# A change to a kernel

A Trainium2 kernel in raw Bass for eight cores. Each change is traced through the code before it is run; then its result is given, and at the end why.

## The inputs

From the reference program:

~~~python
D_MODEL = 1024
BATCH = 16
SEQ = 2048
DEPTH = 1
HEAD_DIM = 64
ROPE_DIM = HEAD_DIM // 4
ROPE_THETA = 500000.0
Q_BLOCK = 128
NSA_HEADS = 8
NSA_GROUPS = 2
NSA_HPG = NSA_HEADS // NSA_GROUPS
CMP_LEN = 32
CMP_STRIDE = 16
CMP_HIDDEN = 256
SLC_LEN = 64
SLC_TOPK = 8
WINDOW = 512
FORCE_BONUS = 1.0e4
DIFF_HEADS = 4
DIFF_V_DIM = 2 * HEAD_DIM
FFN_HIDDEN = ((8 * D_MODEL // 3 + 255) // 256) * 256
DEEPNORM_ALPHA = (2 * DEPTH) ** 0.25
DEEPNORM_BETA = (8 * DEPTH) ** -0.25
NEG = -1.0e30
LN_EPS = 1e-5
RMS_EPS = 1e-5
NSA_Q = NSA_HEADS * HEAD_DIM
NSA_KV = NSA_GROUPS * HEAD_DIM
DIFF_QK = DIFF_HEADS * 2 * HEAD_DIM
DIFF_V = DIFF_HEADS * DIFF_V_DIM
IN_WIDTHS = (NSA_Q, NSA_KV, NSA_KV, NSA_KV, NSA_KV, NSA_KV, NSA_KV, 3 * NSA_HEADS,
             DIFF_QK, DIFF_QK, DIFF_V, 2 * D_MODEL)
IN_IS_VALUE = (False, False, True, False, True, False, True, False, False, False, True, False)
def setup_inputs(seed: int = 0) -> dict:
    key = jax.random.key(seed)
    ks = jax.random.split(key, 20)
    D = D_MODEL
    beta = DEEPNORM_BETA
    def nrm(k, shape, scale):
        return jax.random.normal(k, shape, jnp.float32) * scale
    x = nrm(ks[0], (BATCH, SEQ, D), 1.0)
    in_keys = jax.random.split(ks[1], len(IN_WIDTHS))
    w_in = jnp.concatenate(
        [nrm(kk, (DEPTH, D, w), D ** -0.5 * (beta if is_v else 1.0))
         for kk, w, is_v in zip(in_keys, IN_WIDTHS, IN_IS_VALUE)], axis=-1)
    cmp_pe = nrm(ks[2], (DEPTH, 2, CMP_LEN, HEAD_DIM), 0.1)
    cmp_w1 = nrm(ks[3], (DEPTH, 2, CMP_LEN * HEAD_DIM, CMP_HIDDEN), (CMP_LEN * HEAD_DIM) ** -0.5)
    cmp_b1 = nrm(ks[4], (DEPTH, 2, CMP_HIDDEN), 0.01)
    cmp_w2 = nrm(ks[5], (DEPTH, 2, CMP_HIDDEN, HEAD_DIM), CMP_HIDDEN ** -0.5)
    diff_lambda = nrm(ks[6], (DEPTH, 4, HEAD_DIM), 0.1)
    diff_norm_g = 1.0 + nrm(ks[7], (DEPTH, DIFF_V_DIM), 0.01)
    w_branch_a = nrm(ks[8], (DEPTH, NSA_Q, D), NSA_Q ** -0.5 * beta)
    w_branch_b = nrm(ks[9], (DEPTH, DIFF_V, D), DIFF_V ** -0.5 * beta)
    w_o = nrm(ks[10], (DEPTH, D, D), D ** -0.5 * beta)
    ln1_g = 1.0 + nrm(ks[11], (DEPTH, D), 0.01)
    ln1_b = nrm(ks[12], (DEPTH, D), 0.01)
    w_gate_up = nrm(ks[13], (DEPTH, D, 2 * FFN_HIDDEN), D ** -0.5 * beta)
    w_down = nrm(ks[14], (DEPTH, FFN_HIDDEN, D), FFN_HIDDEN ** -0.5 * beta)
    ln2_g = 1.0 + nrm(ks[15], (DEPTH, D), 0.01)
    ln2_b = nrm(ks[16], (DEPTH, D), 0.01)
    return {"x": x, "w_in": w_in, "cmp_pe": cmp_pe, "cmp_w1": cmp_w1, "cmp_b1": cmp_b1,
            "cmp_w2": cmp_w2, "diff_lambda": diff_lambda, "diff_norm_g": diff_norm_g,
            "w_branch_a": w_branch_a, "w_branch_b": w_branch_b, "w_o": w_o,
            "ln1_g": ln1_g, "ln1_b": ln1_b, "w_gate_up": w_gate_up, "w_down": w_down,
            "ln2_g": ln2_g, "ln2_b": ln2_b}
~~~

## The kernel

This version passes the check below. Parts that the changes do not touch are left out, as marked.

~~~python
import itertools
import math
from contextlib import ExitStack
import numpy as np
import concourse.bass as bass
import concourse.mybir as mybir
from concourse.bass_utils import run_bass_kernel_spmd
F32 = mybir.dt.float32
BF16 = mybir.dt.bfloat16
AF = mybir.ActivationFunctionType
ALU = mybir.AluOpType
AX = mybir.AxisListType
SEQ = 2048
DM = 1024
NTT = 16
NQ = 4
NSEQ = 2
NCORES = 8
BIG = -30000.0
ALPHA = 2.0 ** 0.25
LAMBDA_INIT = 0.8 - 0.6 * math.exp(0.0)
LN_EPS = 1e-5
RMS_EPS = 1e-5
FFN_H = 2816
NHC = 22
OFF = {}
# ... lines 27 to 31 left out
def _rotary(bases):
    bases = list(bases)
    return [b + 8 * r + i for r in range(2) for b in bases for i in range(8)]
def _kmajor(w):
    K, N = w.shape
    return np.ascontiguousarray(w.reshape(K // 128, 128, N).transpose(1, 0, 2))
# ... lines 38 to 56 left out
    out["wo"] = _kmajor(np.asarray(inp["w_o"], np.float32)[0])
    wgu = np.asarray(inp["w_gate_up"], np.float32)[0]
    g = wgu[:, :FFN_H].reshape(DM, NHC, 128)
    u = wgu[:, FFN_H:].reshape(DM, NHC, 128)
    gu = np.concatenate([g, u], axis=2).reshape(DM, NHC * 256)
    out["wgu"] = _kmajor(gu)
    out["wdn"] = _kmajor(np.asarray(inp["w_down"], np.float32)[0])
    w1 = np.asarray(inp["cmp_w1"], np.float32)[0]
    w1r = w1.reshape(2, 16, 128, 2, 128).transpose(0, 3, 2, 1, 4)
    out["w1"] = np.ascontiguousarray(w1r.reshape(4, 128, 16, 128))
    w2 = np.asarray(inp["cmp_w2"], np.float32)[0]
    w2k = np.concatenate([w2[0], w2[0]], axis=1)
    out["w2k"] = _kmajor(w2k)
    out["w2v"] = _kmajor(w2[1])
    b1 = np.asarray(inp["cmp_b1"], np.float32)[0]
    out["b1"] = np.ascontiguousarray(b1.reshape(2, 2, 128).transpose(2, 0, 1).reshape(128, 4))
    pe = np.asarray(inp["cmp_pe"], np.float32)[0]
    pet = pe.reshape(2, 2, 8, 2, 64).transpose(3, 4, 0, 2, 1)
    out["pet"] = np.ascontiguousarray(pet.reshape(128, 32))
    dl = np.asarray(inp["diff_lambda"], np.float32)[0].reshape(1, 256)
    out["dl"] = np.ascontiguousarray(np.broadcast_to(dl, (128, 256)))
    out["ng"] = np.ascontiguousarray(np.asarray(inp["diff_norm_g"], np.float32)[0].reshape(128, 1))
    for n in ("ln1_g", "ln1_b", "ln2_g", "ln2_b"):
        v = np.asarray(inp[n], np.float32)[0].reshape(1, DM)
        out[n] = np.ascontiguousarray(np.broadcast_to(v, (128, DM)))
    out.update(make_consts())
    return out
_CONSTS = None
def make_consts():
    global _CONSTS
    if _CONSTS is not None:
        return _CONSTS
    c = {}
    c["ident"] = np.eye(128, dtype=np.float32)
    c["ones"] = np.ones((128, 128), np.float32)
    half = 8
    inv = (500000.0 ** (-(np.arange(half, dtype=np.float32) * 2.0 / 16.0))).astype(np.float32)
    ang = np.arange(SEQ, dtype=np.float32)[:, None] * inv[None, :]
    cos = np.cos(ang).astype(np.float32).T
    sin = np.sin(ang).astype(np.float32).T
    rc = np.tile(cos, (16, 1))
    rs = np.concatenate([np.tile(sin, (8, 1)), -np.tile(sin, (8, 1))])
    c["ropec"] = rc
    c["ropes"] = rs
    k = np.arange(128)[:, None]
    q = np.arange(128)[None, :]
    tri = np.zeros((128, 256), np.float32)
    tri[:, 0:128] = np.where(k <= q, 0.0, BIG)
    tri[:, 128:256] = np.where(q < k, 0.0, BIG)
    c["tri"] = tri
    e = np.zeros((32, SEQ), np.float32)
    e[np.arange(SEQ) // 64, np.arange(SEQ)] = 1.0
    c["efull"] = e
    ov = np.zeros((128, 33), np.float32)
    cs = np.arange(127)[:, None] * 16
    ss = np.arange(32)[None, :] * 64
    ovl = np.clip(np.minimum(cs + 32, ss + 64) - np.maximum(cs, ss), 0, None).astype(np.float32) / 32.0
    ov[:127, :32] = ovl
    ov[:127, 32] = 1.0
    c["ovaug"] = ov
    valid = np.zeros((128, 16, 32), np.float32)
    addc = np.zeros((128, 16, 32), np.float32)
    for n in range(16):
        tt = n * 128 + np.arange(128)
        tb = (tt // 64)[:, None]
        j = np.arange(32)[None, :]
        v = j <= tb
        f = (j == 0) | (j == tb) | (j == tb - 1)
        valid[:, n, :] = v
        addc[:, n, :] = np.where(v, np.where(f, 1.0e4, 0.0), -1.0)
    c["selvalid"] = valid.reshape(128, 512)
    c["seladdc"] = addc.reshape(128, 512)
    _CONSTS = c
    return c
IN_SHAPES = {
    "x": [NSEQ * SEQ, DM],
    "wn": [128, 8, 10 * 128], "wnv": [128, 8, 280],
    "wd": [128, 8, 10 * 128], "wdv": [128, 8, 512], "wgm": [128, 8, 2048],
    "wa": [128, 4, 1024], "wb": [128, 4, 1024], "wo": [128, 8, 1024],
    "wgu": [128, 8, NHC * 256], "wdn": [128, NHC, 1024],
    "w1": [4, 128, 16, 128], "w2k": [128, 2, 128], "w2v": [128, 2, 64], "b1": [128, 4], "pet": [128, 32],
    "dl": [128, 256], "ng": [128, 1],
    "ln1_g": [128, DM], "ln1_b": [128, DM], "ln2_g": [128, DM], "ln2_b": [128, DM],
    "ident": [128, 128], "ones": [128, 128], "ropec": [128, SEQ], "ropes": [128, SEQ], "tri": [128, 256],
    "efull": [32, SEQ], "ovaug": [128, 33], "selvalid": [128, 512],
    "seladdc": [128, 512],
}
KB = 1024
BASE = 16512
SHARED = {
    "npp": "proj projV cmp1 cmp2", "nap": "nqk npv selT yT",
    "dpp": "dproj dprojV", "dap": "dqk dpv dyT gate", "mgp": "gm0 gm1 bra brb", "wop": "wo hpose",
    "ffp": "ffg ffu dn", "npa": "un_a gt xh sgm",
    "daa": "dexp gth", "dap_p": "dmask dsa dsd gfix", "lnp": "lnr lng_p", "mga": "sg0 sg1", "woa": "hbf h1T lnsq lnx",
    "npv": "un_v nrot hb x2 gT", "nav": "nsm cev wev sev nsel maskv ybf ya",
    "dpa": "dun_a vd_a", "dpv": "dun_v drot vd_v", "dav": "dsm dfree dss dy yb", "mgv": "mt0 mt1 mtd", "lnv": "zt lnstat lnh z2 AT",
    "xf0": "xf0 xz0", "xf1": "xf1 xz1", "xf2": "xf2 xz2", "w0": "wbuf0 dwbuf0", "w1": "wbuf1 dwbuf1",
    "w2": "wbuf2 dwbuf2", "w3": "wbuf3 dwbuf3",
    "ln_g": "lng flng", "ln_b": "lnb flnb",
}
SEM_OF = {signal: sem for sem, signals in SHARED.items() for signal in signals.split()}
class Marks:
    def __init__(self, nc, es, known):
        self.nc, self.es, self.known = nc, es, known
        self.sems, self.count, self.values = {}, {}, {}
    def sem(self, signal):
        name = SEM_OF.get(signal, signal)
        if name not in self.sems:
            self.sems[name] = self.es.enter_context(self.nc.semaphore("s_" + name))
            self.count[name] = 0
        return self.sems[name]
    def tick(self, name, point, by=1):
        sem, of = self.sem(name), SEM_OF.get(name, name)
        self.count[of] += by
        self.values[name, point] = self.count[of]
        return sem, by
    def land(self, name, point):
        return self.tick(name, point, 16)
    def at(self, name, point):
        return self.sem(name), self.known.get((name, point), 1)
def build_nc():
    first = bass.Bass("TRN2", target_bir_lowering=False)
    with ExitStack() as es:
        known = emit(first, es, {})
    nc = bass.Bass("TRN2", target_bir_lowering=False)
    with ExitStack() as es:
        emit(nc, es, known)
    return nc
UNITS = [(kind, j, tg) for kind, j in [("r", 0), ("r", 1), ("c", 0), ("c", 1)] + [("q", j) for j in range(4)]
         + [("k", 0), ("k", 1)] for tg in range(4)]
FREED = {"r": ("un_v",), "q": ("un_v",), "c": ("un_v", "un_a"), "k": ("un_v", "un_a")}
NPT = 6
def head_before(k1):
    s, g, Q, hh = k1
    n = (g * NQ + Q) * 4 + hh - 1
    return s, n // 16, n // 4 % 4, n % 4
def nsa_steps(s):
    units = [(s, g, Q) for g in range(2) for Q in range(NQ)]
    out = []
    def head_banks(u, hh):
        Q = u[2]
        d = [(4 * Q + o, 128 * o, 512, "causal") for o in range(4)]
        p = [(4 * Q - 4 + o, 0, 128 * (o + 1), "old") for o in range(4)]
        if Q == 0:
            return [[("win", d[0])], [("win", d[1]), ("win", d[3])], [("win", d[2]), ("sel", d[2])],
                    [("sel", d[1]), ("sel", d[3])], [("sel", d[0])]]
        banks = [[("win", d[0])], [("win", d[1]), ("win", d[3])], [("win", d[2]), ("win", p[1])],
                 [("win", p[2]), ("win", p[0])], [("win", p[3])]]
        banks += [[("sel", (kb, 0, 512, None))] for kb in range(4 * Q)]
        return banks + [[("sel", d[0])], [("sel", d[1]), ("sel", d[3])], [("sel", d[2])]]
    def add(segs, **more):
        out.append({"segs": segs, "width": max(x[7] + x[6] - x[5] for x in segs),
                    "masked": any(x[8] for x in segs), "unit_starts": False, "selT": None, "yT": [], **more})
    def cmp_step(u, hh):
        add([("cmp", u[1], u[2], hh, 0, 0, 512, 0, "cmp", True, True)])
    for hh in range(4):
        cmp_step(units[0], hh)
    for i, u in enumerate(units):
        base = []
        for hh in range(4):
            banks = head_banks(u, hh)
            left = {kind: sum(x[0] == kind for bank in banks for x in bank) for kind in ("win", "sel")}
            full = dict(left)
            for j in range(0, len(banks), 2):
                segs = []
                for jj, bank in enumerate(banks[j:j + 2]):
                    off = 512 * jj
                    for kind, (kb, c0, c1, mask) in bank:
                        segs.append((kind, u[1], u[2], hh, kb, c0, c1, off, mask, left[kind] == full[kind],
                                     left[kind] == 1))
                        left[kind] -= 1
                        off += c1 - c0
                base.append((hh, j + 2 >= len(banks), segs))
        for j, (hh, last, segs) in enumerate(base):
            add(segs, unit=u, unit_starts=j == 0 and u[2] > 0)
            if j < 4 and i + 1 < len(units):
                cmp_step(units[i + 1], j)
        n0 = len(out) - len(base) - (4 if i + 1 < len(units) else 0)
        if i + 1 < len(units) and units[i + 1][2]:
            out[n0 + 12]["selT"] = units[i + 1]
        ends = [n for n in range(n0, len(out)) for x in out[n]["segs"] if x[0] == "sel" and x[10]]
        out[ends[1] + 3]["yT"].append((u, 0))
        if i:
            out[n0 + 2]["yT"].append((units[i - 1], 1))
    for n, st in enumerate(out):
        st["key"] = (s, n)
    return out
FF_HEAD = [(0, 0), (1, 0), (0, 1), (1, 1), (0, 2), (1, 2), (2, 0), (2, 1), (2, 2), (0, 3), (1, 3), (2, 3)]
FF_AFTER = [8, 9, 12, 13, 16, 17]
EARLY = [(3, 0), (3, 1), (0, 0), (0, 1), (1, 0), (1, 1), (2, 0), (2, 1)]
def ff_tile(half, m):
    if half:
        return m // 4, m % 4, m % 3
    jj, tg = FF_HEAD[m] if m < len(FF_HEAD) else (m // 4, m % 4)
    return jj, tg, 2 if m < 4 else (m + 1) % 3
def ff_last(half, jj):
    return FF_HEAD.index((jj, 3)) if half == 0 and jj < 3 else 4 * jj + 3
NDT = 6
def diff_steps(s):
    out = []
    ends = []
    for H in range(4):
        for Q in range(NQ):
            d = [(4 * Q + o, 128 * o) for o in range(4)]
            every = [[(kb, 0, 0, False)] for kb in range(4 * Q)]
            every += [[(*d[0], 0, True)], [(*d[1], 0, True), (*d[3], 384, True)], [(*d[2], 0, True)]]
            for i, segs in enumerate(every):
                out.append({"segs": segs, "H": H, "Q": Q, "f": H * NQ + Q, "first": i == 0, "last": i == len(every) - 1,
                            "masked": segs[0][3], "width": max(off + 512 - c0 for kb, c0, off, m in segs),
                            "rms": None, "level": None})
            ends.append(len(out) - 1)
    for f, m in enumerate(ends[:-1]):
        out[m + 8]["rms"] = f
        out[m + 6]["level"] = f
    todo, u, before = list(enumerate(ends[:-1])), 0, None
    for n, st in enumerate(out):
        if n % 3 == 0:
            slot = None
            if todo and n >= todo[0][1] + 8:
                slot = "turn", todo.pop(0)[0]
            elif u < 32:
                slot, u = ("gate", u), u + 1
            if slot:
                held, before = before, slot
        st["slot"], st["held"], st["part"] = slot, held, n % 3
    assert u == 32 and not todo
    return out
def emit(nc, es, known):
    M = Marks(nc, es, known)
    tick, land, at = M.tick, M.land, M.at
    D = {n: nc.dram_tensor(n, shp, F32, kind="ExternalInput").ap() for n, shp in IN_SHAPES.items()}
    out_d = nc.dram_tensor("out", [NSEQ * SEQ, DM], F32, kind="ExternalOutput").ap()
    pe, act, dve, pool, sp = nc.tensor, nc.scalar, nc.vector, nc.gpsimd, nc.sync
    where = {}
    def region(name, lo, hi):
        where[name] = [BASE + int(lo * KB), BASE + int(hi * KB)]
    def place(reg, name, shape, dt):
        n = 4 if dt == F32 else 2
        for d_ in shape[1:]:
            n *= d_
        off = (where[reg][0] + 63) // 64 * 64
        assert off + n <= where[reg][1], (name, off + n - where[reg][1])
        where[reg][0] = off + n
        return nc.alloc_sbuf_tensor_at(name, shape, dt, offset=off, align_bytes=64).ap()
    ps = es.enter_context(nc.psum_tensor("ps", [128, 8, 512], F32))
    def pb(i):
        return ps[:, i, :]
    def pbf(i):
        return ps[:, i, :].bitcast(BF16)
    region("const", 0, 4)
    ident = place("const", "ident", [128, 128], BF16)
    ones = place("const", "ones", [128, 128], BF16)
    tri = place("const", "tri", [128, 256], BF16)
    tiny_c = place("const", "tiny_c", [128, 1], F32)
    zero_c = place("const", "zero_c", [128, 1], F32)
    mhalf = place("const", "mhalf", [128, 4], F32)
    neglam = place("const", "neglam", [128, 1], F32)
    gcol = place("const", "gcol", [128, 1], F32)
    region("lam", 140, 144)
    dl = place("lam", "dl", [128, 256], F32)
    ng = place("lam", "ng", [128, 1], F32)
    dltmp = place("lam", "dltmp", [128, 128], F32)
    s12 = place("lam", "s12", [128, 2], F32)
    e12 = place("lam", "e12", [128, 2], F32)
    region("xT", 4, 36)
    xT = place("xT", "xT", [128, 8, SEQ], BF16)
    region("x0", 88, 100)
    region("x1", 195, 199)
    xb = [place("x1", f"xb{i}", [128, DM], BF16) for i in range(2)]
    xf = [place("x0", f"xf{i}", [128, DM], F32) for i in range(3)]
    region("y", 36, 68)
    YA = place("y", "YA", [128, 4, SEQ], BF16)
    YB = place("y", "YB", [128, 4, SEQ], BF16)
    region("nsa", 68, 144)
    Tq = [place("nsa", f"Tq{h}", [128, SEQ], BF16) for h in range(8)]
    QU = [place("nsa", f"QU{j}", [128, SEQ], BF16) for j in range(4)]
    KE = [place("nsa", f"KE{g}", [128, SEQ], BF16) for g in range(2)]
    KW = [place("nsa", f"KW{g}", [128, SEQ], BF16) for g in range(2)]
    VSW = place("nsa", "VSW", [128, NTT, 4, 66], BF16)
    GT = place("nsa", "GT", [128, NTT, 24], F32)
    kcmpL = [place("nsa", f"kcmpL{g}", [128, 128], BF16) for g in range(2)]
    kcmpH = [place("nsa", f"kcmpH{g}", [128, 128], BF16) for g in range(2)]
    VC = [place("nsa", f"VC{g}", [128, 98], BF16) for g in range(2)]
    region("rope", 175, 191)
    ropec = place("rope", "ropec", [128, SEQ], F32)
    ropes = place("rope", "ropes", [128, SEQ], F32)
    region("wbuf", 199, 207.5)
    wbuf = [place("wbuf", f"wbuf{i}", [128, 8, 128], BF16) for i in range(4)]
    region("np0", 36, 68)
    region("np1", 144, 170.5)
    w1h = [place("np0", f"w1h{i}", [128, 16, 128], BF16) for i in range(4)]
    Rr = [place("np0", f"Rr{i}", [128, SEQ], BF16) for i in range(2)]
    tmpA = [place("np0", f"tmpA{i}", [128, 512], F32) for i in range(2)]
    tmpB = [place("np0", f"tmpB{i}", [128, 512], F32) for i in range(2)]
    KC2 = [place("np1", f"KC2{i}", [128, 2, 8, 130], BF16) for i in range(2)]
    wnv = place("np1", "wnv", [128, 8, 280], BF16)
    w2k = place("np1", "w2k", [128, 2, 128], BF16)
    w2v = place("np1", "w2v", [128, 2, 64], BF16)
    b1 = place("np1", "b1", [128, 4], F32)
    hb = [place("np1", f"hb{i}", [128, 1], F32) for i in range(4)]
    gT = place("np1", "gT", [128, 4, 2, 128], BF16)
    region("np2", 191, 199)
    xh = [place("np2", f"xh{i}", [128, 256], F32) for i in range(4)]
    x2 = [place("np2", f"x2{i}", [128, 256], F32) for i in range(2)]
    sgm = [place("np2", f"sgm{i}", [128, 256], F32) for i in range(2)]
    region("sel", 170.5, 175)
    selvalid = place("sel", "selvalid", [128, 16, 32], F32)
    seladdc = place("sel", "seladdc", [128, 16, 32], F32)
    region("na1", 144, 170.5)
    PT = [place("na1", f"PT{i}", [128, 1024], BF16) for i in range(NPT)]
    ysum = [place("na1", f"ysum{i}", [128, 4, 4, 64], F32) for i in range(2)]
    ytmp = place("na1", "ytmp", [128, 4, 64], F32)
    ybf = [place("na1", f"ybf{i}", [128, 4, 128], BF16) for i in range(2)]
    d4 = [place("na1", f"d4{i}", [128, 4], F32) for i in range(2)]
    r4 = [place("na1", f"r4{i}", [128, 4], F32) for i in range(2)]
    rg4 = [place("na1", f"rg4{i}", [128, 4], F32) for i in range(2)]
    pn = place("na1", "pn", [128, 4, 32], F32)
    pri = place("na1", "pri", [128, 4, 32], F32)
    top8 = place("na1", "top8", [128, 4, 8], F32)
    nsel = place("na1", "nsel", [128, 128], BF16)
    region("dif", 68, 117)
    QD = place("dif", "QD", [128, 4, SEQ], BF16)
    KD = place("dif", "KD", [128, 4, SEQ], BF16)
    VD = place("dif", "VD", [128, NTT, 4, 130], BF16)
    region("dwb", 199, 207.5)
    dwbuf = [place("dwb", f"dwbuf{i}", [128, 8, 128], BF16) for i in range(4)]
    region("dwv", 191, 199)
    wdv = place("dwv", "wdv", [128, 8, 512], BF16)
    region("dp", 117, 140)
    dtmpA = [place("dp", f"dtmpA{i}", [128, 512], F32) for i in range(2)]
    dtmpB = [place("dp", f"dtmpB{i}", [128, 512], F32) for i in range(2)]
    dRr = [place("dp", f"dRr{i}", [128, SEQ], BF16) for i in range(2)]
    region("da", 117, 147)
    DT = [place("da", f"DT{i}", [128, 1024], BF16) for i in range(NDT)]
    ac = place("da", "ac", [128, 3, 387], F32)
# ... lines 392 to 402 left out
    MT = place("MT", "MT", [128, 8, SEQ], BF16)
# ... lines 404 to 410 left out
    WA = place("mgw", "WA", [128, 4, 1024], BF16)
    WB = place("mgw", "WB", [128, 4, 1024], BF16)
# ... lines 413 to 419 left out
    WO = place("wo1", "WO", [128, 8, 1024], BF16)
# ... lines 421 to 431 left out
    AT = place("ff0", "AT", [128, 11, SEQ], BF16)
# ... lines 433 to 435 left out
    WDN = place("ff1", "WDN", [128, 11, 1024], BF16)
# ... lines 437 to 440 left out
    def early(t):
        return gx[t][:] if t < 2 else (QD, KD)[t % 2][:, t // 2 - 1, :]
    def z(tt):
        return z2acc[:, (tt + 3) % NTT, :]
    def x_rows(s, tt):
        return D["x"][s * SEQ + tt * 128:s * SEQ + (tt + 1) * 128, :]
    def out_rows(s, tt):
        return out_d[s * SEQ + tt * 128:s * SEQ + (tt + 1) * 128, :]
    def end_stage(eng, name, s, k):
        eng.drain().then_inc(*tick("end_" + name, (s, k)))
        for other in ("pe", "act", "dve", "pool", "sp"):
            if other != name:
                eng.wait_ge(*at("end_" + other, (s, k)))
    def proj(bank, w, tg, width=128):
        for k in range(8):
            mm = pe.matmul(pb(bank)[0:width, :], lhsT=w[:, k, :], rhs=xT[:, k, tg * 512:(tg + 1) * 512],
                           start=k == 0, stop=k == 7)
        return mm
    def x_load(s, tt):
        if tt >= 3:
            sp.wait_ge(*at("xb", (s, tt - 3)))
        sp.dma_start(out=xf[tt % 3][:], in_=x_rows(s, tt)).then_inc(*land(f"xf{tt % 3}", (s, tt)))
    def x_turn(s, tt, bank):
        pe.wait_ge(*at("xb", (s, tt)))
        for k in range(8):
            mm = pe.transpose(out=pbf(bank)[:, k * 128:(k + 1) * 128], in_=xb[tt % 2][:, k * 128:(k + 1) * 128],
                              identity=ident[:])
        mm.then_inc(*tick("xpose", (s, tt)))
    def x_cast(s, tt):
        act.wait_ge(*at(f"xf{tt % 3}", (s, tt)))
        if tt >= 2:
            act.wait_ge(*at("xpose", (s, tt - 2)))
        act.copy(out=xb[tt % 2][:], in_=xf[tt % 3][:]).then_inc(*tick("xb", (s, tt)))
    def x_keep(eng, s, tt, bank):
        eng.wait_ge(*at("xpose", (s, tt)))
        to, got = xT[:, :, tt * 128:(tt + 1) * 128], pbf(bank).rearrange("p (k t) -> p k t", k=8)
        if eng is act:
            act.copy(out=to, in_=got).then_inc(*tick("xT_a", (s, tt)))
        else:
            dve.tensor_copy(out=to, in_=got).then_inc(*tick("xT", (s, tt)))
    def pe_x(s):
        for tt in range(NTT):
            if tt >= 8:
                pe.wait_ge(*at("xT", (s, tt - 8)))
            x_turn(s, tt, tt % 8)
        end_stage(pe, "pe", s, "x")
    def act_x(s):
        for tt in range(NTT):
            x_cast(s, tt)
        end_stage(act, "act", s, "x")
    def dve_x(s):
        for tt in range(NTT):
            x_keep(dve, s, tt, tt % 8)
        end_stage(dve, "dve", s, "x")
    def pool_x(s):
        for u in range(4):
            np_weights(s, u)
        end_stage(pool, "pool", s, "x")
    def sp_x(s):
        for tt in range(NTT):
            x_load(s, tt)
        end_stage(sp, "sp", s, "x")
    def np_weights(s, u):
        if u >= 4:
            pool.wait_ge(*at("proj", (s, 4 * (u - 4) + 3)))
        pool.dma_start(out=wbuf[u % 4][:], in_=D["wn"][:, :, u * 128:(u + 1) * 128],
                       max_dma_last_dim=2048).then_inc(*land(f"wbuf{u % 4}", (s, u)))
    def rotate(s, stage, n, p_, cs, a_, b_, to, done):
        key = (s, stage, n)
        sig = "nrot" if stage == "np" else "drot"
        dve.tensor_tensor(out=a_[:], in0=p_, in1=ropec[:, cs], op=ALU.mult)
        dve.tensor_tensor(out=b_[0:64, :], in0=p_[64:128, :], in1=ropes[64:128, cs], op=ALU.mult)
        dve.tensor_tensor(out=b_[64:128, :], in0=p_[0:64, :], in1=ropes[0:64, cs], op=ALU.mult).then_inc(*tick(sig, key))
        dve.wait_ge(*at(sig, key))
        dve.tensor_tensor(out=to[:, cs], in0=a_[:], in1=b_[:], op=ALU.add).then_inc(*tick(done, (s, n)))
# ... lines 516 to 564 left out
    def np_copies(eng, copy, who, s, n):
        kind, j, tg = UNITS[n]
        g = 0 if eng is act else 1
        rows, p_, t0 = slice(64 * g, 64 * g + 64), pb(n % 8), tg * 512
        eng.wait_ge(*at("proj", (s, n)))
        if kind == "c":
            each = p_[rows, :].rearrange("p (c q two) -> p q two c", q=8, two=2)
            to = KC2[j][:, g, :, 32 * tg:32 * tg + 32]
            copy(out=to[0:64], in_=each[:, :, 0, :])
            copy(out=to[64:128], in_=each[:, :, 1, :]).then_inc(*tick(who, (s, n)))
        else:
            copy(out=(KE, KW)[j][g][0:64, t0:t0 + 512], in_=p_[rows, :]).then_inc(*tick(who, (s, n)))
# ... lines 577 to 628 left out
        def gate(it):
            dve.wait_ge(*at("sgm", (s, it)))
            dve.tensor_tensor(out=gT[:, it].rearrange("p g j -> p (g j)"), in0=xh[it][:], in1=sgm[it % 2][:],
                              op=ALU.mult).then_inc(*tick("gT", (s, it)))
# ... lines 633 to 710 left out
    def pe_na(s):
# ... lines 712 to 729 left out
        def values(n):
            st = steps[n]
            pe.wait_ge(*at("nmask" if st["masked"] else "nexp", (s, n)))
            for kind, g, Q, hh, kb, c0, c1, off, mask, opens, closes in st["segs"]:
                k1 = (s, g, Q, hh)
                if opens and k1 != (s, 0, 0, 0):
                    pe.wait_ge(*at({"cmp": "cev", "win": "wev", "sel": "sev"}[kind], head_before(k1)))
                for c in range(c0, c1, 128):
# ... lines 738 to 741 left out
                    else:
                        acc, v0 = (5, 2) if kind == "win" else (4, 0)
                        mm = pe.matmul(pb(acc)[:, 65 * qb:65 * qb + 65], lhsT=p_, rhs=VSW[:, kb, v0 + g, 0:65],
                                       start=opens and c == c0, stop=closes and c + 128 == c1, skip_group_check=True)
            mm.then_inc(*tick("npv", (s, n)))
        turned = []
        def turns(st):
            if st["selT"] is not None:
                u = st["selT"]
                pe.wait_ge(*at("nsel", u))
                if turned:
                    pe.wait_ge(*at(*turned[-1]))
                turned.append(("maskv", u))
                for i in range(4):
                    mm = pe.transpose(out=pbf(7)[0:32, 512 + i * 128:512 + (i + 1) * 128], in_=nsel[:, i * 32:(i + 1) * 32],
                                      identity=ident[:])
                mm.then_inc(*tick("selT", u))
            for u, pair in st["yT"]:
                turn_y(u, pair)
        def turn_y(u, pair):
            pe.wait_ge(*at("ybf", (*u, 2 * pair + 1)))
            if turned:
                pe.wait_ge(*at(*turned[-1]))
            turned.append(("ya", (*u, pair)))
            for qb in range(4):
                mm = pe.transpose(out=pbf(7)[:, qb * 128:(qb + 1) * 128], in_=ybf[pair][:, qb, :], identity=ident[:])
            mm.then_inc(*tick("yT", (*u, pair)))
        pe.wait_ge(*at("ov0", s))
        pe.wait_ge(*at("ov1", s))
        for n in range(len(steps) + 3):
            if n < len(steps):
                scores(n)
            if n >= 3:
# ... lines 775 to 778 left out
    def act_na(s):
        steps = nsa_steps(s)
        for n, st in enumerate(steps):
            b = 2 * (n % 2)
            act.wait_ge(*at("nqk", (s, n)))
            if n >= NPT:
                act.wait_ge(*at("npv", (s, n - NPT)))
            act.activation(out=PT[n % NPT][:, 0:st["width"]],
                           in_=ps[:, b:b + 2, :].rearrange("p a b -> p (a b)")[:, 0:st["width"]], func=AF.Exp,
                           scale=0.125).then_inc(*tick("nexp", (s, n)))
        end_stage(act, "act", s, "na")
    def pool_na(s):
# ... lines 791 to 794 left out
        for n, st in enumerate(steps):
# ... lines 796 to 798 left out
            for kind, g, Q, hh, kb, c0, c1, off, mask, opens, closes in st["segs"]:
                if mask == "cmp":
                    p_ = PT[n % NPT][:, off:off + 512]
                    af = pool.affine_select(out=p_, in_=p_, pattern=[[1, 512]], compare_op=ALU.is_ge, fill=0.0,
                                            base=Q * 512 - 31, channel_multiplier=-16)
                elif mask == "causal":
                    p_ = PT[n % NPT][:, off:off + 128]
                    af = pool.affine_select(out=p_, in_=p_, pattern=[[1, 128]], compare_op=ALU.is_ge, fill=0.0, base=0,
                                            channel_multiplier=-1)
                elif mask == "old":
                    p_ = PT[n % NPT][:, off + c1 - c0 - 128:off + c1 - c0]
                    af = pool.affine_select(out=p_, in_=p_, pattern=[[-1, 128]], compare_op=ALU.is_gt, fill=0.0, base=0,
                                            channel_multiplier=1)
            af.then_inc(*tick("nmask", (s, n)))
        end_stage(pool, "pool", s, "na")
    def dve_na(s):
# ... lines 815 to 818 left out
        def scale_of(k1, branch, den, i):
            s_, g, Q, hh = k1
            col = g * 12 + hh * 3 + branch
            dve.reciprocal(out=r4[i][:], in_=den).then_inc(*tick("nsm", (k1, branch, 0)))
            dve.wait_ge(*at("nsm", (k1, branch, 0)))
            dve.tensor_tensor(out=rg4[i][:], in0=r4[i][:], in1=GT[:, 4 * Q:4 * Q + 4, col], op=ALU.mult).then_inc(
                *tick("nsm", (k1, branch, 1)))
            dve.wait_ge(*at("nsm", (k1, branch, 1)))
            return rg4[i][:].unsqueeze(2).broadcast_to([128, 4, 64])
        def close_cmp(k1):
# ... lines 829 to 839 left out
            dve.tensor_tensor(out=ysum[Q % 2][:, hh], in0=acc[:, :, 0:64], in1=sc, op=ALU.mult).then_inc(*tick("cev", k1))
            if Q and hh:
                dve.wait_ge(*at("nsm", (k1, "p")))
                dve.tensor_tensor(out=pri[:], in0=pri[:], in1=pn[:], op=ALU.add).then_inc(*tick("nsm", (k1, "s")))
# ... lines 844 to 861 left out
        def masks(u):
            s_, g, Q = u
            cs = slice(Q * 512, (Q + 1) * 512)
            dve.wait_ge(*at("selT", u))
            for hh in range(4):
                mk = dve.tensor_copy(out=Tq[g * 4 + hh][64:96, cs], in_=pbf(7)[0:32, 512:1024])
            mk.then_inc(*tick("maskv", u))
        def close_win(k1):
            s_, g, Q, hh = k1
            acc = pb(5)[:, 0:260].rearrange("p (q e) -> p q e", e=65)
            sc = scale_of(k1, 2, acc[:, :, 64], next(turn) % 2)
            dve.tensor_tensor(out=ytmp[:], in0=acc[:, :, 0:64], in1=sc, op=ALU.mult).then_inc(*tick("wev", k1))
            dve.wait_ge(*at("wev", k1))
            dve.tensor_tensor(out=ysum[Q % 2][:, hh], in0=ysum[Q % 2][:, hh], in1=ytmp[:], op=ALU.add).then_inc(
                *tick("nsm", (k1, "w")))
            dve.wait_ge(*at("nsm", (k1, "w")))
        def close_sel(k1):
            s_, g, Q, hh = k1
            acc = pb(4)[:, 0:260].rearrange("p (q e) -> p q e", e=65)
            sc = scale_of(k1, 1, acc[:, :, 64], next(turn) % 2)
            dve.tensor_tensor(out=ytmp[:], in0=acc[:, :, 0:64], in1=sc, op=ALU.mult).then_inc(*tick("sev", k1))
            dve.wait_ge(*at("sev", k1))
            dve.tensor_tensor(out=ybf[hh // 2][:, :, hh % 2 * 64:hh % 2 * 64 + 64], in0=ysum[Q % 2][:, hh], in1=ytmp[:],
                              op=ALU.add).then_inc(*tick("ybf", k1))
        def keep_y(u, pair):
            s_, g, Q = u
            dve.wait_ge(*at("yT", (*u, pair)))
            dve.tensor_copy(out=YA[:, 2 * g + pair, Q * 512:(Q + 1) * 512], in_=pbf(7)[:, 0:512]).then_inc(
                *tick("ya", (*u, pair)))
        for n, st in enumerate(steps):
            if st["selT"] is not None:
                masks(st["selT"])
            for u, pair in st["yT"]:
                keep_y(u, pair)
            for kind, g, Q, hh, kb, c0, c1, off, mask, opens, closes in st["segs"]:
# ... lines 897 to 900 left out
                if kind == "cmp":
                    close_cmp(k1)
                    if Q and hh == 3:
                        choose((s, g, Q))
                elif kind == "win":
# ... lines 906 to 910 left out
    def sp_na(s):
        end_stage(sp, "sp", s, "na")
    def gate_weights(s, t):
        m, half = EARLY[t] if t < 8 else (t // 2, t % 2)
        c0 = (8 * half + m) * 128
        pool.dma_start(out=mwbuf[t % 4][:], in_=D["wgm"][:, :, c0:c0 + 128], max_dma_last_dim=2048).then_inc(
            *land(f"mwbuf{t % 4}", (s, t)))
    def dp_weights(s, u):
        if u >= 4:
            pool.wait_ge(*at("dproj", (s, 4 * (u - 4) + 3)))
        pool.dma_start(out=dwbuf[u % 4][:], in_=D["wd"][:, :, u * 128:(u + 1) * 128],
                       max_dma_last_dim=2048).then_inc(*land(f"dwbuf{u % 4}", (s, u)))
    def dp_taker(n):
        return "dun_v" if n < 8 or n % 2 else "dun_a"
    def pe_dp(s):
        for n in range(40):
# ... lines 927 to 942 left out
    def dp_copy(eng, copy, s, n):
        j, tg = n // 4 - 2, n % 4
        eng.wait_ge(*at("dproj", (s, n)))
        copy(out=(QD if j < 4 else KD)[:, j % 4, tg * 512:(tg + 1) * 512], in_=pb(n % 8)).then_inc(*tick(dp_taker(n), (s, n)))
    def act_dp(s):
        for n in range(8, 40, 2):
            dp_copy(act, act.copy, s, n)
        for tt in range(1, NTT, 2):
            act.wait_ge(*at("dprojV", (s, tt)))
            act.copy(out=VD[:, tt, :, 0:128], in_=pb(tt % 8).rearrange("p (h e) -> p h e", h=4)).then_inc(
                *tick("vd_a", (s, tt)))
        end_stage(act, "act", s, "dp")
# ... lines 955 to 967 left out
    def pool_dp(s):
        for u in range(4, 10):
            dp_weights(s, u)
        pool.wait_ge(*at("dun_v", (s, 7)))
        for t in range(2):
            gate_weights(s, t)
        end_stage(pool, "pool", s, "dp")
# ... lines 975 to 987 left out
    def pe_da(s):
        steps = diff_steps(s)
        def scores(n):
            st = steps[n]
            b = 2 * (n % 2)
            if n >= 2:
                pe.wait_ge(*at("dexp", (s, n - 2)))
            H, Q = st["H"], st["Q"]
            for kb, c0, off, causal in st["segs"]:
                for c in range(2):
                    rows = slice(64 * c, 64 * c + 64)
                    mm = pe.matmul(pb(b + c)[:, off:off + 512 - c0], lhsT=KD[rows, H, kb * 128:(kb + 1) * 128],
                                   rhs=QD[rows, H, Q * 512 + c0:Q * 512 + 512], start=True, stop=True)
            mm.then_inc(*tick("dqk", (s, n)))
        def values(n):
# ... lines 1003 to 1005 left out
            for j, (kb, c0, off, causal) in enumerate(st["segs"]):
                for i in range(8):
                    c, qb = i // 4, i % 4
                    if 128 * qb < c0:
                        continue
                    if st["first"] and f and i % 3 == 0:
                        pe.wait_ge(*at("dfree", (s, f - 1, i // 3)))
                    p0 = 512 * c + off + 128 * qb - c0
                    mm = pe.matmul(pb(4 + i // 3)[:, i % 3 * 129:i % 3 * 129 + 129], lhsT=DT[n % NDT][:, p0:p0 + 128],
                                   rhs=VD[:, kb, st["H"], 0:129], start=st["first"] and i % 3 == 0,
                                   stop=kb == 4 * st["Q"] + qb, skip_group_check=True)
            mm.then_inc(*tick("dpv", (s, n)))
        def gate(st):
            u, part = st["slot"][1], st["part"]
            t, tg = u // 4, u % 4
            if part == 0:
                if tg == 0:
                    pe.wait_ge(*at(f"mwbuf{t % 4}", (s, t)))
                seventh(st)
            for k in range(3 * part, min(3 * part + 3, 8)):
                mm = pe.matmul(pb(7), lhsT=mwbuf[t % 4][:, k, :], rhs=xT[:, k, tg * 512:(tg + 1) * 512], start=k == 0,
                               stop=k == 7)
            if part == 2:
                mm.then_inc(*tick("gate", (s, u)))
        def seventh(st):
            if st["held"]:
                kind, i = st["held"]
                pe.wait_ge(*at("yb" if kind == "turn" else "gth", (s, i)))
        def turn(f):
            pe.wait_ge(*at("dy", (s, f)))
            for qb in range(4):
                mm = pe.transpose(out=pbf(7)[:, qb * 128:(qb + 1) * 128], in_=ydb[f % 2][:, qb, :], identity=ident[:])
            mm.then_inc(*tick("dyT", (s, f)))
        for n in range(len(steps) + 3):
            kind = None
            if n < len(steps):
                scores(n)
                st = steps[n]
                kind = st["slot"][0] if st["slot"] else None
                if kind == "turn" and st["part"] == 0:
                    seventh(st)
                    turn(st["slot"][1])
                if kind == "gate" and st["part"] == 2:
                    gate(st)
            if n >= 3:
                values(n - 3)
            if kind == "gate" and st["part"] < 2:
                gate(st)
        return turn
    def act_da(s):
        steps = diff_steps(s)
        for n, st in enumerate(steps):
# ... lines 1058 to 1062 left out
            act.activation(out=DT[n % NDT][:].rearrange("p (c q) -> p c q", c=2)[:, :, 0:w], in_=ps[:, b:b + 2, 0:w],
                           func=AF.Exp, scale=0.125).then_inc(*tick("dexp", (s, n)))
            if st["part"] == 2 and st["slot"] and st["slot"][0] == "gate":
                u = st["slot"][1]
                act.wait_ge(*at("gate", (s, u)))
# ... lines 1068 to 1070 left out
    def pool_da(s):
# ... lines 1072 to 1079 left out
        def root(f):
            pool.wait_ge(*at("dss", (s, f)))
            if f >= 3:
                pool.wait_ge(*at("dy", (s, f - 3)))
            pool.tensor_scalar(out=rst4[f % 3][:], in0=ss4[f % 2][:], scalar1=128.0 * RMS_EPS, scalar2=None,
                               op0=ALU.add).then_inc(*tick("dsa", (s, f)))
            pool.wait_ge(*at("dsa", (s, f)))
            pool.tensor_tensor(out=rst4[f % 3][:], in0=rst4[f % 3][:], in1=mhalf[:], op=ALU.pow).then_inc(
                *tick("dsd", (s, f)))
        def gate(u):
            t, tg = u // 4, u % 4
            if t >= 2 and u % 8 == 0:
                pool.wait_ge(*at("dqk", (s, 36 * (t // 2) - 1)))
            pool.wait_ge(*at("gth", (s, u)))
            pool.tensor_scalar(out=early(t)[:, tg * 512:(tg + 1) * 512], in0=gth[u % 2][:], scalar1=0.5, scalar2=0.5,
                               op0=ALU.mult, op1=ALU.add).then_inc(*tick("gfix", (s, u)))
            if tg == 3:
                gate_weights(s, t + 4)
        for n, st in enumerate(steps):
            if st["rms"] is not None:
                root(st["rms"])
            if n and steps[n - 1]["part"] == 2 and steps[n - 1]["slot"] and steps[n - 1]["slot"][0] == "gate":
                gate(steps[n - 1]["slot"][1])
            if not st["masked"]:
                continue
            pool.wait_ge(*at("dexp", (s, n)))
            for kb, c0, off, causal in st["segs"]:
                p_ = DT[n % NDT][:].rearrange("p (c q) -> p c q", c=2)[:, :, off:off + 128]
                af = pool.affine_select(out=p_, in_=p_, pattern=[[0, 2], [1, 128]], compare_op=ALU.is_ge, fill=0.0,
                                        base=0, channel_multiplier=-1)
            af.then_inc(*tick("dmask", (s, n)))
        root(15)
        if steps[-1]["slot"] and steps[-1]["slot"][0] == "gate":
            gate(steps[-1]["slot"][1])
    def dve_da(s):
# ... lines 1115 to 1144 left out
        def level(f):
            dve.wait_ge(*at("dsd", (s, f)))
            if f >= 2:
                dve.wait_ge(*at("dyT", (s, f - 2)))
            dve.tensor_tensor(out=ydb[f % 2][:], in0=od[f % 3][:], in1=rst4[f % 3][:].unsqueeze(2).broadcast_to([128, 4, 128]),
                              op=ALU.mult).then_inc(*tick("dy", (s, f)))
            dve.wait_ge(*at("dy", (s, f)))
        def keep(f):
            H, Q = f // NQ, f % NQ
            dve.wait_ge(*at("dyT", (s, f)))
            dve.tensor_scalar(out=YB[:, H, Q * 512:(Q + 1) * 512], in0=pbf(7)[:, 0:512], scalar1=gcol[:, 0:1], scalar2=None,
                              op0=ALU.mult).then_inc(*tick("yb", (s, f)))
        for n, st in enumerate(steps):
            if st["level"] is not None:
                level(st["level"])
            if st["part"] == 0 and st["slot"] and st["slot"][0] == "turn":
                keep(st["slot"][1])
            if st["last"]:
# ... lines 1163 to 1165 left out
    def sp_da(s):
        sp.dma_start(out=lng[:], in_=D["ln1_g"]).then_inc(*land("lng", s))
# ... lines 1168 to 1203 left out
    def act_mg(s):
        for n in range(1, 32, 2):
            i = n // 2 % 2
            act.wait_ge(*at("gm0", (s, n)))
            if n >= 4:
                act.wait_ge(*at("mt1", (s, n - 4)))
            act.activation(out=sg0[i][:], in_=pb(0), func=AF.Sigmoid).then_inc(*tick("sg0", (s, n)))
            act.wait_ge(*at("gm1", (s, n)))
            act.activation(out=sg1[i][:], in_=pb(1), func=AF.Sigmoid).then_inc(*tick("sg1", (s, n)))
    def dve_mg(s):
        for n in range(32):
# ... lines 1215 to 1220 left out
            else:
                t = EARLY.index((m, 0))
                gates = [early(t)[:, cs], early(t + 1)[:, cs]]
                dve.wait_ge(*at("gfix", (s, 4 * t + 7)))
# ... lines 1225 to 1234 left out
    def pool_mg(s):
        for t in range(12, 16):
            pool.wait_ge(*at(f"gm{t % 2}", (s, 8 * (t // 2 - 6) + 7)))
            gate_weights(s, t)
        pool.wait_ge(*at("mt1", (s, 30)))
        for j in range(3):
            ff_weights(s, j)
    def z_load(s, tt):
        if tt >= 8:
            sp.wait_ge(*at("zt", (s, tt - 8)))
        sp.dma_start(out=z(tt), in_=x_rows(s, tt)).then_inc(*land(f"xz{tt % 8}", (s, tt)))
    def sp_mg(s):
        sp.wait_ge(*at("yb", (s, 15)))
        for tt in range(8):
            z_load(s, tt)
    def ln_stats(z, st6_, mv_, key):
        dve.bn_stats(out=st6_[:, 0, :], in_=z[:, 0:512])
        dve.bn_stats(out=st6_[:, 1, :], in_=z[:, 512:1024]).then_inc(*tick("lnstat", (*key, 0)))
        dve.wait_ge(*at("lnstat", (*key, 0)))
        dve.bn_aggr(out=mv_[:], in_=st6_[:]).then_inc(*tick("lnstat", (*key, 1)))
    def ln_centre(z_, mv_, key):
        act.wait_ge(*at("lnstat", (*key, 1)))
        act.activation(out=z_, in_=z_, func=AF.Identity, bias=mv_[:, 0:1], scale=-1.0).then_inc(*tick("lnx", key))
    def ln_root(mv_, rstd_, key):
        pool.wait_ge(*at("lnstat", (*key, 1)))
        pool.tensor_scalar(out=rstd_[:, 0:1], in0=mv_[:, 1:2], scalar1=LN_EPS, scalar2=None, op0=ALU.add).then_inc(
            *tick("lnr", (*key, "e")))
        pool.wait_ge(*at("lnr", (*key, "e")))
        pool.tensor_tensor(out=rstd_[:, 0:1], in0=rstd_[:, 0:1], in1=mhalf[:, 0:1], op=ALU.pow).then_inc(
            *tick("lnr", (*key, 0)))
    def ln_gain(z_, g_, key):
        pool.wait_ge(*at("lnx", key))
        pool.tensor_tensor(out=z_, in0=z_, in1=g_[:], op=ALU.mult).then_inc(*tick("lng_p", key))
    def ln_shift(z_, rstd_, b_, key):
        dve.wait_ge(*at("lng_p", key))
        dve.wait_ge(*at("lnr", (*key, 0)))
        dve.scalar_tensor_tensor(out=z_, in0=z_, scalar=rstd_[:, 0:1], in1=b_[:], op0=ALU.mult, op1=ALU.subtract,
                                 reverse1=True).then_inc(*tick("lnh", key))
    def pe_wo(s):
        def turn(t_):
            i = t_ % 2
            pe.wait_ge(*at("hbf", (s, t_)))
            if t_ >= 2:
                pe.wait_ge(*at("h1T", (s, t_ - 2)))
            for k in range(8):
                mm = pe.transpose(out=pbf(6 + i)[:, k * 128:(k + 1) * 128], in_=hbf[i][:, k * 128:(k + 1) * 128],
                                  identity=ident[:])
            mm.then_inc(*tick("hpose", (s, t_)))
        for tt in range(NTT + 2):
# ... lines 1284 to 1300 left out
            if tt in FF_AFTER:
                pe_ff_tile(s, 0, FF_AFTER.index(tt))
        pe_ff_tile(s, 0, len(FF_AFTER))
        turn(NTT - 1)
    def act_wo(s):
        for tt in range(NTT + 3):
# ... lines 1307 to 1315 left out
            if tt == NTT + 2:
                act_ff_tile(s, 0, len(FF_AFTER))
            if tt >= 3:
                t_ = tt - 3
# ... lines 1320 to 1322 left out
            if tt in FF_AFTER:
                act_ff_tile(s, 0, FF_AFTER.index(tt))
    def dve_wo(s):
        for tt in range(NTT + 2):
# ... lines 1327 to 1340 left out
            if tt in FF_AFTER:
                dve_ff_tile(s, 0, FF_AFTER.index(tt))
    def pool_wo(s):
        pool.wait_ge(*at("lng", s))
        for tt in range(NTT):
            ln_root(mv[tt % 4], rstd[tt % 4], (s, "wo", tt))
            ln_gain(z(tt), lng, (s, "wo", tt))
    def sp_wo(s):
        sp.wait_ge(*at("brb", (s, 31)))
        sp.dma_start(out=lnb[:], in_=D["ln1_b"]).then_inc(*land("lnb", s))
        for tt in range(8, NTT):
            if tt == 13:
                sp.wait_ge(*at("mtd", (s, 31)))
            z_load(s, tt)
    def ff_weights(s, j):
        if j >= 3:
            half, jj = divmod(j - 3, 11)
            pool.wait_ge(*at("ffu", (s, half, ff_last(half, jj))))
        pool.dma_start(out=wgub[j % 3][:], in_=D["wgu"][:, :, j * 256:(j + 1) * 256],
                       max_dma_last_dim=2048).then_inc(*land(f"wgub{j % 3}", (s, j)))
    def pe_ff_tile(s, half, m):
        jj, tg, pair = ff_tile(half, m)
        j, b, cs = 11 * half + jj, 2 * pair, slice(tg * 512, (tg + 1) * 512)
        before = {1: 0, 2: 1, 3: 2, 4: 3}.get(m, m - 3) if half == 0 else m - 3
        if tg == 0:
            pe.wait_ge(*at(f"wgub{j % 3}", (s, j)))
        if half == 0 and m < len(FF_HEAD):
            pe.wait_ge(*at("h1T", (s, 4 * tg + 3)))
        if half and m < 3:
            pe.wait_ge(*at("z2", (s, 0, 12 + m)))
        elif half == 0 and m in (5, 6):
            pe.wait_ge(*at("zt", (s, 9 + m)))
        elif before >= 0:
# ... lines 1374 to 1376 left out
        mm.then_inc(*tick("ffg", (s, half, m)))
        if before >= 0 and not (half == 0 and m in (5, 6)):
            pe.wait_ge(*at("AT", (s, half, before)))
        for k in range(8):
            mm = pe.matmul(pb(b + 1), lhsT=wgub[j % 3][:, k, 128:256], rhs=h1T[:, k, cs], start=k == 0, stop=k == 7)
        mm.then_inc(*tick("ffu", (s, half, m)))
    def pe_ff(s):
        def next_x(t_):
            if t_ >= 2:
                pe.wait_ge(*at("xT_a", (s + 1, t_ - 2)))
            else:
                pe.wait_ge(*at("z2", (s, 0, NTT - 1)))
            x_turn(s + 1, t_, 6 + t_ % 2)
        for half in range(2):
            for m in range(0 if half else len(FF_AFTER) + 1, 44):
                pe_ff_tile(s, half, m)
            pe.wait_ge(*at("wdn", (s, half, 10)))
            ring = 4 - half
            for tt in range(NTT):
# ... lines 1396 to 1406 left out
                mm.then_inc(*tick("dn", (s, half, tt)))
                if half and s + 1 < NSEQ and tt >= 1:
                    next_x(tt - 1)
        if s + 1 < NSEQ:
            next_x(NTT - 1)
        end_stage(pe, "pe", s, "ff")
    def act_ff_tile(s, half, m):
        b = 2 * ff_tile(half, m)[2]
        act.wait_ge(*at("ffg", (s, half, m)))
        if m >= 2:
            act.wait_ge(*at("AT", (s, half, m - 2)))
        act.activation(out=sgt[m % 2][:], in_=pb(b), func=AF.Silu).then_inc(*tick("sgt", (s, half, m)))
    def act_ff(s):
        for half in range(2):
            for m in range(0 if half else len(FF_AFTER) + 1, 44):
                act_ff_tile(s, half, m)
        for tt in range(NTT + 2):
# ... lines 1424 to 1433 left out
    def dve_ff_tile(s, half, m):
        jj, tg, pair = ff_tile(half, m)
        dve.wait_ge(*at("sgt", (s, half, m)))
        dve.wait_ge(*at("ffu", (s, half, m)))
        if half:
            dve.wait_ge(*at("dn", (s, 0, 4 * tg + 3)))
        dve.tensor_tensor(out=AT[:, jj, tg * 512:(tg + 1) * 512], in0=pb(2 * pair + 1), in1=sgt[m % 2][:],
                          op=ALU.mult).then_inc(*tick("AT", (s, half, m)))
    def dve_ff(s):
        for half in range(2):
            for m in range(0 if half else len(FF_AFTER), 44):
                dve_ff_tile(s, half, m)
            for tt in range(NTT):
# ... lines 1447 to 1464 left out
    def pool_ff(s):
        for half in range(2):
            for jj in range(11):
                if half or jj >= 3:
                    ff_weights(s, 11 * half + jj)
                if jj == 2:
# ... lines 1471 to 1593 left out
_NC_CACHE = {}
# ... lines 1595 to 1609 left out
~~~

## The check

Each version is built for the chip and then run in the instruction-level simulator with its race detector on. The run must end, and the outputs must be finite and agree with the reference within bounds. A version can fail by a data race, a semaphore race, a deadlock, NaN or inf, wrong values, a read of memory that it has not written, or a refusal by the build. The simulator fills memory that was never written with NaN and refuses most reads of bytes that still belong to an earlier tile.

## Change 1, to the kernel above

~~~diff
--- before.py
+++ after.py
@@ -209,10 +209,8 @@
                     "masked": any(x[8] for x in segs), "unit_starts": False, "selT": None, "yT": [], **more})
     def cmp_step(u, hh):
         add([("cmp", u[1], u[2], hh, 0, 0, 512, 0, "cmp", True, True)])
-    for hh in range(4):
-        cmp_step(units[0], hh)
     for i, u in enumerate(units):
-        base = []
+        base, n0 = [], len(out)
         for hh in range(4):
             banks = head_banks(u, hh)
             left = {kind: sum(x[0] == kind for bank in banks for x in bank) for kind in ("win", "sel")}
@@ -227,13 +225,15 @@
                         left[kind] -= 1
                         off += c1 - c0
                 base.append((hh, j + 2 >= len(banks), segs))
+        after = [1, 3, 5, 7] if i == 0 else [0, 2, 4, 6] if len(base) == 12 else [0, 3, 6, 9]
         for j, (hh, last, segs) in enumerate(base):
+            if i == 0 and j % 3 == 0:
+                cmp_step(u, hh)
             add(segs, unit=u, unit_starts=j == 0 and u[2] > 0)
-            if j < 4 and i + 1 < len(units):
-                cmp_step(units[i + 1], j)
-        n0 = len(out) - len(base) - (4 if i + 1 < len(units) else 0)
+            if j in after and i + 1 < len(units):
+                cmp_step(units[i + 1], after.index(j))
         if i + 1 < len(units) and units[i + 1][2]:
-            out[n0 + 12]["selT"] = units[i + 1]
+            out[n0 + (16 if i == 0 or len(base) > 12 else 12)]["selT"] = units[i + 1]
         ends = [n for n in range(n0, len(out)) for x in out[n]["segs"] if x[0] == "sel" and x[10]]
         out[ends[1] + 3]["yT"].append((u, 0))
         if i:
~~~

### Trace

1. The diff, hunk by hunk, all of it inside `nsa_steps`.
 - Hunk 1a removes the loop that emitted four `cmp_step(units[0], hh)` before any unit. It touches step numbers, and so every `(s, n)` key: `nqk`, `nexp`, `nmask`, `npv`, the `PT[n % NPT]` slot and the score bank pair `2 * (n % 2)`.
 - Hunk 1b sets `n0 = len(out)` at the start of a unit, replacing the later computed `n0`.
 - Hunk 2a adds `after`, the list of base indices after which the next unit's cmp steps come.
 - Hunk 2b puts unit 0's own cmp steps before base steps 0, 3, 6 and 9.
 - Hunk 2c moves the next unit's cmp steps from `j < 4` to `j in after`.
 - Hunk 2d moves `selT` to offset 16 or 12.
 - No buffer, shape or pool is added. The order of cmp steps changes, and with it the order of `cev` ticks on the `nav` semaphore.

2. Sizes. For Q = 0, `head_banks` returns 5 banks. Taken in pairs that is 3 steps a head, so `len(base)` is 12. For Q > 0 there are 5 + 4Q + 3 banks, so 4 + 2Q steps a head: 24, 32 and 40 for Q = 1, 2, 3. The j % 3 test of hunk 2b therefore hits j = 0, 3, 6, 9, where `hh` is 0, 1, 2, 3. Unit 0 gets all four of its own cmp steps, each before its head's window steps.

3. The order for unit 0 by hand. Write c for unit 0's cmp, C for unit 1's, b for base steps. With `after = [1, 3, 5, 7]`:
 0 c0, 1 b0, 2 b1, 3 C0, 4 b2, 5 c1, 6 b3, 7 C1, 8 b4, 9 b5, 10 C2, 11 c2, 12 b6, 13 b7, 14 C3, 15 b8, 16 c3, 17 b9, 18 b10, 19 b11.
 That is 20 steps, and unit 1 starts at n0 = 20. Before the change all four c steps came first, so every C followed every c. Now C0 is step 3 while c3 is step 16.

4. Does anything assume that cmp steps run in head order? In `values`: `if opens and k1 != (s, 0, 0, 0): pe.wait_ge(*at({"cmp": "cev", "win": "wev", "sel": "sev"}[kind], head_before(k1)))`. A cmp segment is built with opens True, so every one except (s, 0, 0, 0) waits. For C0, k1 = (s, 0, 1, 0). `head_before` gives n = (0*4 + 1)*4 + 0 - 1 = 3, then (s, 3//16, 3//4 % 4, 3 % 4) = (s, 0, 0, 3). So the PE, in `values(3)`, waits for `cev` of head (s, 0, 0, 3), which belongs to c3, step 16.

5. What value is that? `at` returns the count recorded in the first emission under that point, on the semaphore `SEM_OF["cev"]`, which is `nav`. The other signals on `nav` (`nsm`, `wev`, `sev`, `nsel`, `maskv`, `ybf`, `ya`) are ticked on the printed lines by DVE instructions. The threshold is therefore the number of `nav` ticks up to and including `close_cmp` of c3 in the DVE's program. Only DVE progress to step 16 of `for n, st in enumerate(steps)` meets it. The default of 1 in `known.get` does not apply, because c3 does tick `cev` in the first emission.

6. Can the DVE reach step 16 while the PE stands in `values(3)`? The waits before each close (the lines after the `for kind, g, Q, ...` header in `dve_na`) are left out, as are the lines that call `values` and `turns` in `pe_na`. A printed wait is enough, however. The sel part of a Q = 0 head closes in its third step, so `ends` for unit 0 is [4, 9, 15, 19], and `out[ends[1] + 3]["yT"]` puts (unit 0, pair 0) on step 12. The DVE at step 12 runs `keep_y`, whose first line is `dve.wait_ge(*at("yT", (*u, pair)))`, before it gets to step 16.

7. When does the PE tick that `yT`? `turn_y` ticks it after `pe.wait_ge(*at("ybf", (*u, 2 * pair + 1)))`, that is head 1's `ybf`. The DVE writes that in `close_sel` for step 9, from bank 4. The PE fills that bank in `values(9)`, after `values(3)` in PE program order. The loop `for n in range(len(steps) + 3)` with `if n >= 3` also shows values lagging scores by three, so `values(3)` comes at iteration 6, before any work of step 12. `yT` and `npv` share the semaphore `nap`, so the threshold for this `yT` also counts `npv` of steps 3 to 11, none of which the stuck PE has ticked.

8. The cycle is then closed on printed lines: PE `values(3)` waits for DVE `cev` of step 16. DVE step 16 stands behind its wait for `yT` at step 12. That `yT` stands behind PE `values(3)`. Each engine executes its waits in its own program order, so neither can pass. Could another engine supply the missing `nav` count? None of its signals in `SHARED` is ticked outside DVE code on the printed lines, so no.

9. Does anything fail before this point? PE work before the stall is scores 0 to 6 and values 0 to 2. c0 is the exempt head (s, 0, 0, 0). b0 and b1 open win and sel of the same exempt head, so they take no `head_before` wait. The ysum slot for head 0 is written by `close_cmp` at step 0 and added to by `close_win` at step 2, in that order on DVE with `nsm` waits between the dependent operations. The scores keep to alternating bank pairs by step number, and the `PT` slots 0 to 5 see their first use, with step 6 guarded by `npv` of step 0. Nothing printed here is a hazard.

10. The remaining places, briefly.
 - `selT` offset for i = 0 is 16: C3 sits at step 14, so `choose` of unit 1 precedes the turn.
 - For 24 or 32 base steps, `after = [0, 3, 6, 9]` puts the last cmp step at n0 + 9 + 3 + 1 = n0 + 13, with `selT` at n0 + 16.
 - For unit 4 (12 base steps, i > 0), the last cmp step is n0 + 6 + 3 + 1 = n0 + 10, with `selT` at n0 + 12. Each order holds.
 - The ysum slots alternate by Q parity, also from Q = 3 to Q = 0, so early cmp writes of the next unit use the other slot.
 - In units 1 to 7 the cmp steps stay in head order, so `head_before` always names an earlier step. Only unit 0 breaks the order.

11. Step 4 also recurs the other way: c1 at step 5 waits for c0, which is satisfied, yet the PE never arrives there. C0 alone decides.

12. Weighing. The blocked wait at step 3 of the first sequence depends on no timing: the PE waits for a DVE increment that itself lies behind later PE work. It is met on every schedule, and no earlier race, NaN or build refusal was found. The forecast is that the run never ends: a deadlock between PE and DVE in the attention stage of sequence 0.

Verdict before the run: it deadlocks (chance of passing: 2 in 100).

### Result

The version deadlocked.

~~~text
DeadlockException: Deadlock detected!
simulate(): machine quiescent with 5 timeline(s) still parked — deadlock:
  Core 0: DVE waits for PE, PE waits for DVE.
  Core 0: DVE is stuck at I-24387 (EventSemaphore, just before kernel.py:832): s_nap (Sem129) is 10 and must be >= 11. PE I-1064 (Matmult, kernel.py:741) would add 1, but comes 4 instructions after I-1060, where PE is stuck; 1025 more instructions would add to it.
  Core 0: PE is stuck at I-1060 (EventSemaphore, just before kernel.py:741): s_nav (Sem132) is 8 and must be >= 70. DVE I-24388 (TensorScalarPtr, kernel.py:832) would add 1, but comes 1 instruction after I-24387, where DVE is stuck; 947 more instructions would add to it.
  Core 0: PL is stuck at I-29730 (EventSemaphore, just before kernel.py:802): s_nexp (Sem130) is 7 and must be >= 8. ACT I-20295 (Activation, kernel.py:786) would add 1, but comes 2 instructions after I-20293, where ACT is stuck; 488 more instructions would add to it.
  Core 0: SP is stuck at I-32097 (EventSemaphore): s_end_pe (Sem106) is 2 and must be >= 3. PE I-4093 (Drain, just after kernel.py:767) would add 1, but comes 3033 instructions after I-1060, where PE is stuck; 6 more instructions would add to it.
  Core 0: ACT is stuck at I-20293 (EventSemaphore, just before kernel.py:786): s_nap (Sem129) is 10 and must be >= 12. PE I-1064 (Matmult, kernel.py:741) would add 1, but comes 4 instructions after I-1060, where PE is stuck; 1025 more instructions would add to it.
~~~

## Trying a fix

Steps 4 to 8 of the trace found it. PE stands in `values(3)` for `s_nav` 70, the `cev` of unit 0's head 3; DVE stands at 8, needing `s_nap` 11, which is the `npv` of that same step 3. All of unit 0's cmp steps must precede unit 1's.

~~~diff
--- before.py
+++ after.py
@@ -226,8 +226,8 @@
                         off += c1 - c0
                 base.append((hh, j + 2 >= len(banks), segs))
-        after = [1, 3, 5, 7] if i == 0 else [0, 2, 4, 6] if len(base) == 12 else [0, 3, 6, 9]
+        after = [3, 4, 5, 6] if i == 0 else [0, 2, 4, 6] if len(base) == 12 else [0, 3, 6, 9]
         for j, (hh, last, segs) in enumerate(base):
-            if i == 0 and j % 3 == 0:
-                cmp_step(u, hh)
+            if i == 0 and j < 4:
+                cmp_step(u, j)
             add(segs, unit=u, unit_starts=j == 0 and u[2] > 0)
             if j in after and i + 1 < len(units):
~~~

Unit 0's cmp steps become 0, 2, 4 and 6, each before its head's window, and unit 1's become 8, 10, 12 and 14. Every `head_before` then names an earlier step. `choose` stays at step 14, ahead of `selT` at 16. The `yT` turn moves to step 14, where it needs only step 11's `ybf`. The main risk is the left-out PE line that calls `turns`: if it does not lag like `values`, `selT` could block. Chance of passing: 85 in 100.

The patched version passed the check.

The run confirms that the new order lets the program end with outputs within bounds; it did not go on a chip. The patch cures the fault and adds no wait. It gives up the even spread of unit 0's cmp steps, now before base steps 0 to 3, and moves unit 1's to follow base steps 3 to 6. The forecast's doubt about where `turns` is called was a guess at left-out lines. No other printed place needs mending.

## Why change 1 failed

The rule comes from the code: a cmp step's PE wait names the `cev` of `head_before(k1)`, so that head's cmp step must come earlier in the list. Before the change, the loop over `cmp_step(units[0], hh)` ran first and gave that order. The Trainium skill's page on debugging hangs lists unsatisfiable semaphore waits as a cause, and this cycle needs no timing, so a chip would hang too (not run).

The trace in hindsight. The forecast of a deadlock was right, and step 4 decided it.

Steps 6 to 8 close the cycle through "its wait for `yT` at step 12". That dependency exists, but the DVE never gets there: it parks at step 3, on a wait in left-out lines.

Step 5 is false where it says that "`nsel`" is ticked on the printed lines: no printed line ticks it, since `choose` is left out. Step 7 is wrong in a detail where it gives the filling of bank 4 to `values(9)` alone: head 1's sel part opens in `values(8)` and closes in `values(9)`. Step 6 is wrong in a detail: the `yT` wait is the first instruction of `keep_y` but not its "first line", which is `s_, g, Q = u`.

The first run reported no earlier failure, as step 9 expected, but did not reach the later offsets of step 10. The patched version keeps them and passed, which agrees with that step.

To carry over. When steps of a generated schedule are interleaved, recompute for each moved step which point its wait names, as `head_before` does here, and check that this point's producer comes earlier in the new order.
